# A change to a kernel

A Trainium2 kernel in Tile. Each change is traced through the code before it is run; then its result is given, and at the end why.

## The inputs

From the reference program:

~~~python
D_MODEL = 1024
BATCH = 1
SEQ = 256
DEPTH = 2
GRID_W = 64
CTX_LEN = 256
NORM_EPS = 1e-6
N_MOD = 6
D_RNN = 1024
LRU_HEADS = 16
LRU_BW = D_RNN // LRU_HEADS
LRU_C = 8.0
CONV_W = 4
CONV_LEFT = 2
RET_HEADS = 8
RET_DK = 64
RET_DV = 128
RET_CHUNK = 128
ATT_HEADS = 16
ATT_KV_HEADS = 4
ATT_HD = 64
ATT_WIN = 128
ATT_BLOCK = 128
ROPE_BASE = 10000.0
N_GROUPS = 4
EXPERTS_PER_GROUP = 8
N_EXPERTS = N_GROUPS * EXPERTS_PER_GROUP
TOP_K = 2
D_EXPERT = 512
MOE_BLOCK = 128
N_BRANCHES = 3
IN_SPLITS = (D_RNN, D_RNN, RET_HEADS * RET_DK, RET_HEADS * RET_DK, RET_HEADS * RET_DV,
             RET_HEADS * RET_DV, ATT_HEADS * ATT_HD, ATT_KV_HEADS * ATT_HD, ATT_KV_HEADS * ATT_HD,
             N_BRANCHES * D_MODEL)
D_IN = sum(IN_SPLITS)
CTX_STATE_PARTS = (0, 3, 4, 7, 8)
kernel_name = 'hybrid_lru_retention_swa_hmoe_dit'
~~~

The reference program's inputs, by name, type and shape:

~~~text
x: float32 [1, 256, 1024]
c: float32 [1, 1024]
ctx: float32 [1, 256, 1024]
c_ctx: float32 [1024]
w_mod: float32 [2, 1024, 6144]
b_mod: float32 [2, 6144]
norm1_g: float32 [2, 1024]
norm2_g: float32 [2, 1024]
w_in: float32 [2, 1024, 9728]
lru_conv_w: float32 [2, 4, 1024]
lru_conv_b: float32 [2, 1024]
lru_wa: float32 [2, 2, 16, 64, 64]
lru_ba: float32 [2, 2, 1024]
lru_wx: float32 [2, 2, 16, 64, 64]
lru_bx: float32 [2, 2, 1024]
lru_lambda: float32 [2, 2, 1024]
ret_lambda: float32 [2, 2, 8]
attn_sink: float32 [2, 16]
w_branch_a: float32 [2, 1024, 1024]
w_branch_b: float32 [2, 1024, 1024]
w_branch_c: float32 [2, 1024, 1024]
w_out: float32 [2, 1024, 1024]
router_group_w: float32 [2, 1024, 4]
router_group_b: float32 [2, 4]
router_expert_w: float32 [2, 1024, 32]
router_expert_b: float32 [2, 32]
expert_w_gate: float32 [2, 32, 1024, 512]
expert_w_up: float32 [2, 32, 1024, 512]
expert_w_down: float32 [2, 32, 512, 1024]
final_norm_g: float32 [1024]
~~~

## The kernel

This version passes the check below. Parts that the changes do not touch are left out, as marked.

~~~python
import collections
import math
from contextlib import ExitStack
import numpy as np
import concourse.bass as bass
import concourse.tile as tile
from concourse import mybir
from concourse._compat import with_exitstack
F32 = mybir.dt.float32
F32R = mybir.dt.float32r
I32 = mybir.dt.int32
AF = mybir.ActivationFunctionType
ALU = mybir.AluOpType
AX = mybir.AxisListType
P = 128
D = 1024
KT = D // P
SEG = 256
DEPTH = 2
EPS = 1e-6
D_IN = 9728
C_AX, C_AY, C_BQ, C_BK, C_BV, C_BG, C_CQ, C_CK, C_CV, C_GATE = (
    0, 1024, 2048, 2560, 3072, 4096, 5120, 6144, 6400, 6656)
NE = 32
DE = 512
CAP = 64
NEG = -1e30
RET_ORDER = [[[], [], [], [], ["k0", "q0", "v0", "g0", "v1", "g1", "k1", "q1", "v2", "g2", "v3", "g3"]],
             [["k0"], ["v0"], ["v1"], ["v2"], ["k1", "q0", "g0", "q1", "g1", "g2", "v3", "g3"]]]
RET_ORDER = [[[(s[0], int(s[1])) for s in part] for part in parts] for parts in RET_ORDER]
def _const_table():
    f32 = np.float32
    cols, at = [], {}
    def put(name, a):
        a = np.asarray(a, f32).reshape(P, -1)
        at[name] = (sum(c.shape[1] for c in cols), a.shape[1])
        cols.append(a)
    def inv(dim):
        return (f32(10000.0) ** (-(np.arange(0, dim, 2, dtype=f32) / f32(dim)))).astype(f32)
    pos = np.arange(SEG, dtype=f32)
    p = np.arange(P)
    dd = p % 64
    row, col = np.floor(pos / 64).astype(f32), (pos % 64).astype(f32)
    base = np.where((dd < 32)[:, None], row[None, :], col[None, :]).astype(f32)
    def rot(half):
        r = np.zeros((P, P), f32)
        for m in range(P):
            if m % (2 * half) < half:
                r[m + half, m] = -1.0
            else:
                r[m - half, m] = 1.0
        return r
# ... lines 53 to 70 left out
def body(ctx: ExitStack, tc: tile.TileContext, A, cst, at, out):
    nc = tc.nc
    sb = ctx.enter_context(tc.tile_pool(name="sb", bufs=1))
    psp = ctx.enter_context(tc.tile_pool(name="psp", bufs=8, space=bass.MemoryType.PSUM))
    BUFS = {"uT": 4, "yhl": 4, "y32": 2, "mg": 2, "raw": 2, "ws": 6, "dc": 1, "t4": 7, "t2": 11, "da": 1}
    SIZE = {"uT": 2048, "yhl": 2048, "y32": 2048, "mg": 2048, "raw": 2048, "ws": 1024, "dc": 2048, "t4": 1024,
            "t2": 512, "da": 640}
    cnt = [0]
    def T(tag, shape, dt=F32, name=None):
        cnt[0] += 1
        n = int(np.prod(shape[1:]))
        if tag in BUFS:
            assert n <= SIZE[tag], (tag, shape)
            return sb.tile(list(shape), dt, tag=tag, bufs=BUFS[tag], name=f"{name or tag}_{cnt[0]}",
                           padded_shape=[P, *shape[1:]] if shape[0] != P else None)
        return sb.tile(list(shape), dt, tag=tag, name=f"{name or tag}_{cnt[0]}")
    def S(shape, dt=F32, name="sm", bufs=2):
        cnt[0] += 1
        return sb.tile(list(shape), dt, tag=name, bufs=bufs, name=f"{name}_{cnt[0]}")
    def PS(shape, name="ps"):
        cnt[0] += 1
        return psp.tile(list(shape), F32, tag="ps", bufs=8, name=f"{name}_{cnt[0]}")
    act, dve, pool, pe = nc.scalar, nc.vector, nc.gpsimd, nc.tensor
    NCOL, NDR, NDA = cst.shape[1], at["cosa"][0], at["id"][0]
    cs = sb.tile([P, NCOL - NDA], F32, tag="cst", name="cst")
    nc.sync.dma_start(cs, cst[:, NDA:])
    dcs = {}
    def load_tables():
        dcs["r"] = T("dc", [P, NDR], name="dcr")
        nc.sync.dma_start(dcs["r"], cst[:, :NDR])
        dcs["a"] = T("da", [P, at["am"][0] - NDR], name="dca")
        nc.sync.dma_start(dcs["a"], cst[:, NDR:at["am"][0]])
    def load_mask():
        am = T("t2", [P, 2, P], name="am")
        nc.sync.dma_start(am, cst[:, at["am"][0]:NDA].rearrange("p (t n) -> p t n", t=2))
        dve.tensor_copy(amr, am)
    def C(name):
        o, n = at[name]
        if o >= NDA:
            return cs[:, o - NDA:o - NDA + n]
        return dcs["r"][:, o:o + n] if o < NDR else dcs["a"][:, o - NDR:o - NDR + n]
    amr = sb.tile([P, 2, P], F32R, tag="amr", name="amr")
    ident = C("id")
    identr = sb.tile([P, P], F32R, tag="identr", name="identr")
    dve.tensor_copy(identr, ident)
    ones = sb.tile([P, P], F32, tag="ones", name="ones")
    dve.memset(ones, 1.0)
    mhalf = sb.tile([P, 16], F32, tag="mhalf", name="mhalf")
    dve.memset(mhalf, -0.5)
    def rsqrt(dst, src, scale, n):
        pool.tensor_scalar(dst, src, scale, EPS, op0=ALU.mult, op1=ALU.add)
        pool.tensor_tensor(dst, dst, mhalf[:, :n].rearrange("p (a b) -> p a b", b=dst.shape[2])
                           if len(dst.shape) == 3 else mhalf[:, :n], op=ALU.pow)
    hd = tc.dram_tile([SEG, D], F32, name="h_dram")
    def src_rows(L, t):
        if L == 0:
            return A["ctx"][0, t * P:(t + 1) * P] if t < 2 else A["x"][0, (t - 2) * P:(t - 1) * P]
        return hd[(t - 2) * P:(t - 1) * P]
    class Dense:
        def __init__(self, seq):
            self.seq, self.at, self.raws, self.parts = seq, 0, {}, {}
        def load(self, upto):
            for i in range(len(self.raws), min(upto + 1, len(self.seq))):
                w2d, c0 = self.seq[i]
                self.raws[i] = T("raw", [P, 8, 256])
                nc.sync.dma_start(self.raws[i], w2d[:, c0:c0 + 256].rearrange("(k p) n -> p k n", p=P))
        def split(self, upto):
            for i in range(len(self.parts), min(upto + 1, len(self.seq))):
                self.load(i)
                raw, his, los = self.raws[i], [], []
                for kh in range(2):
                    hi = T("ws", [P, 4, 256], F32R, name="whi")
                    lo = T("ws", [P, 4, 256], F32R, name="wlo")
                    act.copy(hi, raw[:, 4 * kh:4 * kh + 4])
                    dve.tensor_sub(lo, raw[:, 4 * kh:4 * kh + 4], hi.bitcast(F32))
                    his.append(hi)
                    los.append(lo)
                self.parts[i] = his, los
        def ahead(self):
            self.load(self.at + 1)
            self.split(self.at)
        def step(self):
            i = self.at
            self.at += 1
            self.split(i)
            self.load(i + 2)
            self.split(i + 1)
            return self.parts[i]
        def T(self, x, n0, n1):
            xhi, xlo = x
            his, los = self.step()
            ps = [PS([P, n1 - n0], "pT") for _ in range(2)]
            for kh in range(2):
                for j in range(2):
                    for k in range(4):
                        kk = 4 * kh + k
                        wh, wl = his[kh][:, k, j * P:(j + 1) * P], los[kh][:, k, j * P:(j + 1) * P]
                        pe.matmul(ps[j], wh, xhi(kk)[:, n0:n1], start=kk == 0, stop=False)
                        pe.matmul(ps[j], wh, xlo(kk)[:, n0:n1], start=False, stop=False)
                        pe.matmul(ps[j], wl, xhi(kk)[:, n0:n1], start=False, stop=kk == 7)
                    tick()
            return ps
        def first(self, x):
# ... lines 174 to 176 left out
            for kh in range(2):
# ... lines 178 to 180 left out
                for c in range(2):
                    hi = T("ws", [P, 4, 256], F32R, name="whi")
                    lo = T("ws", [P, 4, 256], F32R, name="wlo")
                    act.copy(hi, self.raws[c][:, 4 * kh:4 * kh + 4])
                    dve.tensor_sub(lo, self.raws[c][:, 4 * kh:4 * kh + 4], hi.bitcast(F32))
                    parts.append((hi, lo))
                if kh:
                    self.at = 2
# ... lines 189 to 203 left out
        def N(self, x, t0, t1):
# ... lines 205 to 207 left out
            for b in range(t0 // 2, t1 // 2):
                ps = PS([P, 2, 256], "pN")
                for i in range(2):
# ... lines 211 to 217 left out
                    tick()
                res.append(ps)
            return res
    def dense_list(L):
        w, seq = A["w_in"][L], []
        at_ = {"k": C_BK, "q": C_BQ, "v": C_BV, "g": C_BG}
        for c in range(5):
            if c < 4:
                seq += [(w, C_AX + 256 * c), (w, C_AY + 256 * c)]
            seq += [(w, at_[op] + 256 * i) for op, i in RET_ORDER[L][c]]
        def br(x, nm):
            return [s for dc in range(4) for s in ((w, C_GATE + D * x + 256 * dc), (A[nm][L], 256 * dc))]
        def cq(g):
            return [(w, C_CQ + 256 * g)]
# ... lines 232 to 236 left out
    sT = sb.tile([P, 8, 32], F32, tag="sT", name="sT")
# ... lines 238 to 245 left out
    hs = {}
    for t in range(4):
        hs[t] = T("t4", [P, D], name="h0")
        nc.sync.dma_start(hs[t], src_rows(0, t))
    def load_mod0(i, half, kq, tag):
        w = T(tag, [P, 4, 512], name="wmod")
        nc.sync.dma_start(w, A["w_mod"][0, :, i * D + 512 * half:i * D + 512 * half + 512]
                          .rearrange("(p k) n -> p k n", k=8)[:, 4 * kq:4 * kq + 4])
        return w
    def load_mod(L, i, kq, tag):
        w = T(tag, [P, 2, D], name="wmod")
        nc.sync.dma_start(w, A["w_mod"][L, :, i * D:(i + 1) * D]
                          .rearrange("(p k) n -> p k n", k=8)[:, 2 * kq:2 * kq + 2])
        return w
    def load_bias(L, i):
        bt = T("t2", [P, SEG], name="bmod")
        pool.memset(bt, 0.0)
        for m in range(2):
            src = A["b_mod"][L, i * D:(i + 1) * D]
            if L == 0 and i < 2:
                nc.sync.dma_start(bt[m::32, :].rearrange("g (h n) -> g h n", h=2),
                                  src.rearrange("(h g n) -> g h n", h=2, g=4))
            else:
                nc.sync.dma_start(bt[m::32, :], src.rearrange("(g n) -> g n", g=4))
        return bt
    wmod, bmod = {}, {}
    rows, lam_all = [T("t2", [96, P], name="rows") for _ in range(DEPTH)], T("t2", [P, 64], name="lam")
    sinkb = sb.tile([P, 32], F32, tag="sinkb", name="sinkb")
    def load_small(n):
        if n == 2:
            for dst, nm in ((lam_all[:, 32:64], "ret_lambda"), (sinkb, "attn_sink")):
                nc.sync.dma_start(dst, bass.AP(tensor=A[nm].tensor, offset=A[nm].offset, ap=[[0, P], [1, 32]]))
            return
        L = 0 if n < 2 else 1
        for o, nr, nm in (((0, 8, "norm1_g"), (8, 32, "lru_conv_w"), (40, 8, "lru_conv_b")) if n == 0 else
                          ((48, 16, "lru_ba"), (64, 16, "lru_bx"), (80, 16, "lru_lambda")) if n == 1 else
                          ((0, 8, "norm1_g"), (8, 32, "lru_conv_w"), (40, 8, "lru_conv_b"), (48, 16, "lru_ba"),
                           (64, 16, "lru_bx"), (80, 16, "lru_lambda"))):
            src = A[nm][L] if len(A[nm].shape) == 2 else A[nm][L].rearrange("j d -> (j d)")
            nc.sync.dma_start(rows[L][o:o + nr, :], src.rearrange("(r c) -> r c", c=P))
# ... lines 286 to 295 left out
    def vectors(L):
        ps = PS([P, 96])
        pe.transpose(ps, rows[L], ident[:96, :96])
        vt = sb.tile([P, 96], F32, tag=f"vec{L}", name=f"vec{L}")
        dve.tensor_copy(vt, ps)
        dve.tensor_scalar(vt[:, 48:80], vt[:, 48:80], 0.5, None, op0=ALU.mult)
        dve.tensor_copy(lam_all[:, 16 * L:16 * L + 16], vt[:, 80:96])
        vec.append(vt)
    sp = sb.tile([P, 64], F32, tag="sp", name="sp")
    spm = sb.tile([P, 2, 32], F32, tag="spm", name="spm")
    nsp = sb.tile([P, 32], F32, tag="nsp", name="nsp")
    def softplus():
        mx, ab, kf, r, e, w = (T("t2", [P, 64], name=f"spx{i}") for i in range(6))
        ki = T("t2", [P, 64], I32, name="spi")
        MAGIC = 12582912.0
# ... lines 311 to 364 left out
    def mod_half(half):
# ... lines 366 to 373 left out
        for i in (1, 0):
# ... lines 375 to 380 left out
            dve.tensor_copy(modT[0][i][:, :, 4 * half:4 * half + 4].rearrange("p m g -> p g m"),
                            pt.rearrange("p (g x) -> p g x", g=4)[:, :, 0:2])
    def bcast(dst, dram_row):
        nc.sync.dma_start(dst, bass.AP(tensor=dram_row.tensor, offset=dram_row.offset, ap=[[0, P], [1, D]]))
    soon, pend, fills, ticks, rate = collections.deque(), collections.deque(), [iter(())], [0], [1.0]
    def tick():
        ticks[0] += 1
        while soon:
            soon.popleft()()
        for _ in range(int(ticks[0] * rate[0]) - int((ticks[0] - 1) * rate[0])):
            if pend:
                pend.popleft()()
        if ticks[0] % 4:
            next(fills[0], None)
    def drain():
        while soon:
            soon.popleft()()
        while pend:
            pend.popleft()()
    def staged(units, step):
        rows = collections.defaultdict(list)
        for u, stages in enumerate(units):
            for off, order, fn in stages:
                rows[u * step + off].append((order, u, fn))
        return [[f for _, _, f in sorted(rows[n], key=lambda r: r[:2])] for n in range(min(rows), max(rows) + 1)]
    def push(rows):
        for fs in rows:
            pend.append(lambda fs=fs: [f() for f in fs])
    def split(dst_hi, dst_lo, src):
        act.copy(dst_hi, src)
        dve.tensor_sub(dst_lo, src, dst_hi.bitcast(F32))
# ... lines 412 to 414 left out
        def rest():
            pr = PS([P, SEG], "prot")
            pe.matmul(pr, C("rot" + kind), x[:, SEG:], start=True, stop=True)
            tmp = T("t2", [P, SEG], name="rtmp")
            dve.tensor_mul(tmp, pr, C("sin" + kind))
            dve.tensor_mul(x[:, SEG:], x[:, SEG:], C("cos" + kind))
            dve.tensor_add(x[:, SEG:], x[:, SEG:], tmp)
            if then:
                then(x)
        soon.append(rest)
        return x
    def rms_scale(x, junk):
        ss = S([P, 1], name="ss", bufs=4)
        act.activation(junk, x, AF.Square, accum_out=ss)
        rs = S([P, 1], name="rs", bufs=4)
        rsqrt(rs, ss, 1.0 / D, 1)
        return rs
    def norm1(L, hs):
        xs = {}
        xt = [T("uT", [P, 2, D], name="xn") for _ in range(2)]
# ... lines 435 to 464 left out
        def modulate(half, n):
            if early:
                mod_half(half)
            s1, ck = modT[L][0], slice(4 * half, 4 * half + n)
            dve.scalar_tensor_tensor(a1[:, :, ck], modT[L][1][:, :, ck], 1.0, vt[:, None, ck].to_broadcast([P, 2, n]),
                                     op0=ALU.add, op1=ALU.mult)
            for k in range(4 * half, 4 * half + n):
                u = us[k] if early else T("t2", [P, 4, P], name="u")
                act.activation(u[:, 0:2], us[k][:, 0:2], AF.Identity, scale=a1[:, 1, k:k + 1], bias=s1[:, 1, k:k + 1])
                dve.tensor_scalar(u[:, 2:4], us[k][:, 2:4], a1[:, 0, k:k + 1], s1[:, 0, k:k + 1],
                                  op0=ALU.mult, op1=ALU.add)
                split(hi[k // 4][:, k % 4], lo[k // 4][:, k % 4], u.rearrange("p t n -> p (t n)"))
# ... lines 477 to 483 left out
    def load_lru_w(L, c):
        wb = lru_w[L, c] = T("t4", [P, 2, 4, P], name="lruw")
        ms = pool.memset(wb, 0.0)
        if L and c == 0:
            tc.keep_in_program_order(ms)
        for di in range(2):
            for ty, nm in enumerate(("lru_wa", "lru_wx")):
                for par in range(2):
                    nc.sync.dma_start(
                        wb[64 * par:64 * par + 64, :, 2 * di + ty, 64 * par:64 * par + 64],
                        A[nm][L, di, 4 * c + par:4 * c + 4:2].rearrange("k i j -> i k j"))
    def lru(L, dn, u, q0, between):
        vt = vec[L]
        y = [T("y32", [P, 4, 512], name="ya") for _ in range(2)]
        for c in range(4):
            lru_block(L, dn, u, q0, vt, y, c)
            between(c)
        return y
# ... lines 502 to 505 left out
        px, py = dn.first(x) if dn.at == 0 and q0 == 0 else (dn.T(x, 0, 512), None)
# ... lines 507 to 537 left out
        py = py or dn.T(x, q0, 512)
# ... lines 539 to 549 left out
        def root():
            act.activation(st["T"], st["T"], AF.Sqrt, scale=-1.0)
# ... lines 552 to 575 left out
    def retention(L, dn, x, q0):
# ... lines 577 to 597 left out
        def score(h, jt):
            d, r = H[h], slice(64 * (h % 2), 64 * (h % 2) + 64)
            if jt == 0:
                d["sA"] = T("t2" if L else "t4", [P, 2, 512 - q0], name="rsA")
            ps = PS([P, 512], "prs")
            pe.matmul(ps[:, q0:], d["k"][r, jt * P:(jt + 1) * P], d["q"][r, q0:], start=True, stop=True)
            o = P - P * jt
            dve.tensor_mul(d["sA"][:, jt].rearrange("p (s n) -> p s n", n=SEG),
                           ps.rearrange("p (s n) -> p s n", s=2)[:, s0:], d["tab"][:, s0:, o:o + SEG])
        def score_lat(h):
            d, r = H[h], slice(64 * (h % 2), 64 * (h % 2) + 64)
            sB = d["sB"] = T("t2", [P, 2, SEG], name="rsB")
            ps = PS([P, 2, SEG], "prs2")
            for jt in range(2):
                pe.matmul(ps[:, jt], d["k"][r, SEG + jt * P:SEG + (jt + 1) * P], d["q"][r, SEG:], start=True, stop=True)
            for jt in range(2):
                o = P - P * jt
                dve.tensor_mul(sB[:, jt], ps[:, jt], d["tab"][:, 0, o:o + SEG])
        def value(h, ts):
            d, hh = H[h], h % 2
            if "py" not in d:
                d["py"] = PS([P, 4, P], "pry")
            for t in ts:
                ops = [(d["sA"][:, jt, (t - t0) * P:(t - t0 + 1) * P], jt) for jt in range(2)]
                if t >= 2:
                    ops += [(d["sB"][:, jt, (t - 2) * P:(t - 1) * P], 2 + jt) for jt in range(2)]
                for n, (sc, kt) in enumerate(ops):
                    pe.matmul(d["py"][:, t], sc, d["v"][:, kt, hh * P:(hh + 1) * P], start=n == 0, stop=n == len(ops) - 1)
# ... lines 626 to 639 left out
        def put(h):
            d, hh = H[h], h % 2
            if "y" not in st:
                st["y"] = [T("y32", [P, 4, 512], name="yb") for _ in range(2)]
            pt = PS([P, 4, P], "pryT")
            for t in range(t0, 4):
                pe.transpose(pt[:, t], d["sg"][:, t - t0, hh * P:(hh + 1) * P], ident)
            act.activation(st["y"][h // 4][:, h % 4, q0:], pt[:, t0:].rearrange("p t n -> p (t n)"), AF.Copy, scale=0.5)
# ... lines 648 to 652 left out
        K, Q, V = {}, {}, {}
        def keys(c):
            pk = dn.T(x, 0, 512)
            kt = T("t4", [P, 2, 512], name="rk2") if L else [T("t2", [P, 512], name="rk") for _ in range(2)]
            for i in range(2):
                K[2 * c + i] = rope_T(pk[i], 0.125, 0, "r", "rk", dst=kt[:, i] if L else kt[i])
        def queries(c):
            pq = dn.T(x, q0, 512)
            for i in range(2):
                Q[2 * c + i] = rope_T(pq[i], 1.0, q0, "r", "rq")
        def values(pr):
            V[pr] = T("t4", [P, 4, 256], name="rv")
            for b, ps in enumerate(dn.N(x, 0, 4)):
                act.copy(V[pr][:, 2 * b:2 * b + 2], ps)
        def gates(pr):
            sg = T("t2", [P, 2, 256], name="rg") if L else T("t4", [P, 4, 256], name="rg")
            for b, ps in enumerate(dn.N(x, t0, 4)):
                o = sg[:, 2 * b:2 * b + 2]
                act.activation(o, ps, AF.Tanh, scale=0.5)
                dve.scalar_tensor_tensor(o, o, 1.0, ps, op0=ALU.add, op1=ALU.mult)
            for hh in range(2):
                H[2 * pr + hh].update(k=K[pr], q=Q[pr], v=V[pr], sg=sg)
            n = 6 if pr else 7
            push(rows[:n] if pr < 3 else rows)
            del rows[:n]
        run = {"k": keys, "q": queries, "v": values, "g": gates}
        def early(c):
            for op, i in RET_ORDER[L][c]:
                run[op](i)
        def late(steps):
            for n, (op, i) in enumerate(RET_ORDER[L][4]):
                run[op](i)
                if n == (5 if L else 1):
                    push(steps)
            return st
        return early, late
    def attention(L, dn, x, q0):
        t0 = q0 // P
        pk = dn.T(x, 0, 512)
        ks, ys, Q = [], {}, [None] * 4
# ... lines 693 to 733 left out
        def scale(d, ts):
            nt, pr, e = len(ts), d["p"], d["e"]
            dve.tensor_add(e[:, :nt], e[:, :nt], d["s"][:, :nt])
            dve.reciprocal(e[:, :nt], e[:, :nt])
            for i in range(nt):
                n = 512 // nt
                dve.tensor_scalar(pr[:, i * n:(i + 1) * n], pr[:, i * n:(i + 1) * n], e[:, i:i + 1], None, op0=ALU.mult)
        def flip(d, on_act):
            pt = PS([P, 4, P], "pat")
            for j in range(4):
                pe.transpose(pt[:, j], d["p"][:, j * P:(j + 1) * P], ident)
            d["pT"] = T("t2", [P, 4, P], name="apT")
            if on_act:
                act.copy(d["pT"], pt)
            else:
                dve.tensor_copy(d["pT"], pt)
        def value(G, pTs, g, hg):
            if hg == 0:
                G["py"] = PS([P, 4, P], "pay")
            nk = len(pTs[0])
            for kt in range(nk):
                for i in range(2):
                    pe.matmul(G["py"][64 * i:64 * i + 64, hg], v[:, kt, g * 64:g * 64 + 64], pTs[i][kt],
                              start=kt == 0, stop=kt == nk - 1, tile_position=(0, 64 * i))
# ... lines 758 to 771 left out
        def unit(d, g, hg, ts, more):
            units.append([(0, 0, lambda: score(d, g, hg, ts)), (1, 3, lambda: scale(d, ts)),
                          (2, 2, lambda n=len(units): flip(d, n % 2 == 0))] + more)
        for g in range(4):
            for s in range(q0 // SEG, 2):
                G = {}
                for hg in range(4):
                    ds = [{} for _ in range(1 if s == 0 else 2)]
                    def val(G=G, ds=ds, g=g, hg=hg, s=s):
                        value(G, [[ds[0]["pT"][:, 2 * i + kt] for kt in range(2)] for i in range(2)] if s == 0
                              else [[d["pT"][:, kt] for kt in range(4)] for d in ds], g, hg)
                    for i, d in enumerate(ds):
                        more = []
                        if i == len(ds) - 1:
                            more = [(3, 1, val)]
                            if hg == 3:
                                more.append((4, 4, lambda a=(G, g, s): put(*a)))
                        unit(d, g, hg, (0, 1) if s == 0 else (2 + i,), more)
        rows = staged(units, 1)
        per = 7 if q0 else 11
        def parts(qr, res):
            q = T("t4", [P, 2, 512], F32R, name="aq2")
            for hh in range(2):
                r, o = slice(64 * hh, 64 * hh + 64), slice(64 - 64 * hh, 128 - 64 * hh)
                act.copy(q[r, hh, q0:], qr[r, q0:])
                dve.tensor_sub(q[o, hh, q0:], qr[r, q0:], q[r, hh, q0:].bitcast(F32))
            res.append(q)
        def query(g):
            pq = dn.T(x, q0, 512)
            Q[g] = []
            for i in range(2):
                rope_T(pq[i], 0.125, q0, "a", "aq", lambda qr: parts(qr, Q[g]))
            push(rows[per * g:per * g + per] if g < 3 else rows[per * g:])
        return ys, query
    def split_y(y, q0, tag="yhl"):
        res = {}
        def part(k):
            if not res.get(k // 4):
                res[k // 4] = [T(tag[k // 4] if isinstance(tag, tuple) else tag, [P, 4, 512], F32R, name="y" + nm)
                               for nm in ("hi", "lo")]
            hi, lo = res[k // 4]
            yy = y() if callable(y) else y
            tc.keep_in_program_order(act.copy(hi[:, k % 4, q0:], yy[k // 4][:, k % 4, q0:]))
            dve.tensor_sub(lo[:, k % 4, q0:], yy[k // 4][:, k % 4, q0:], hi[:, k % 4, q0:].bitcast(F32))
        get = (lambda k: res[k // 4][0][:, k % 4]), (lambda k: res[k // 4][1][:, k % 4])
        return get, [[lambda k=k: part(k), lambda k=k: part(k + 1)] for k in range(0, 8, 2)]
    def gate(dn, u, q0):
        ths = []
        for p in dn.T(u, q0, 512):
            th = T("t2", [P, 512 - q0], name="gth")
            act.activation(th, p, AF.Tanh, scale=0.5)
            ths.append(th)
        return ths
    def product(x, dc, dn, y, ths, q0, mg):
        pb = dn.T(y, q0, 512)
        for j in range(2):
            d = 2 * dc + j
            dst = mg[d // 4][:, d % 4, q0:]
            if x == 0:
                dve.scalar_tensor_tensor(dst, ths[j], 1.0, pb[j], op0=ALU.add, op1=ALU.mult)
            else:
                dve.scalar_tensor_tensor(ths[j], ths[j], 1.0, pb[j], op0=ALU.add, op1=ALU.mult)
                dve.tensor_add(dst, dst, ths[j])
    def by_block(v):
        return v.rearrange("p (k q) -> p q k", k=8)
    def out_proj(L, dn, mm, q0, ex):
        t0 = q0 // P
        m2 = T("mg", [P, 2, D], name="mod2")
        for m in range(2 if L == 0 else 1):
            bcast(m2[:, m], mod_d[L][2][m])
        a2 = T("mg", [P, 2, D], name="a2")
        g2 = T("t4", [P, D], name="g2")
        bcast(g2, A["norm2_g"][L])
        for m in range(2 if L == 0 else 1):
            bcast(a2[:, m], mod_d[L][4][m])
            dve.scalar_tensor_tensor(a2[:, m], a2[:, m], 1.0, g2, op0=ALU.add, op1=ALU.mult)
        hs, vs, ss = {}, {}, S([P, 4, 4], name="vss", bufs=1)
        for t in range(t0, 4):
            hs[t] = T("t4", [P, D], name="h")
            nc.sync.dma_start(hs[t], src_rows(L, t))
        if L == 0:
            v01 = T("uT", [P, 2, D], name="v01")
            vs = {t: v01[:, t] for t in range(2)}
        vs.update((t, T("t4", [P, D], name="v")) for t in (2, 3))
        for nch in range(4):
            ps = dn.N(mm, t0, 4)
            if nch < 2:
                ex.load((7 if nch else 3) if L else (5 if nch else 1))
            for b in range(t0 // 2, 2):
                for i in range(2):
                    t = 2 * b + i
                    tmp = T("t2", [P, 256], name="otmp")
                    cc = slice(256 * nch, 256 * nch + 256)
                    dve.scalar_tensor_tensor(tmp, ps[b - t0 // 2][:, i], 0.5, m2[:, 1 - b, cc], op0=ALU.mult, op1=ALU.mult)
                    dve.tensor_add(hs[t][:, cc], hs[t][:, cc], tmp)
                    q = slice(32 * nch, 32 * nch + 32)
                    dve.tensor_mul(by_block(vs[t])[:, q], hs[t][:, cc].rearrange("p (q k) -> p q k", k=8),
                                   a2[:, 1 - b, cc].rearrange("p (q k) -> p q k", k=8))
                    act.activation(tmp, hs[t][:, cc], AF.Square, accum_out=ss[:, t, nch:nch + 1])
        return hs, vs, ss
    def onehot(R, qd, NTL):
        OH = T("ws", [P, NTL, 4, CAP], F32R, name="OH")
        dve.tensor_tensor(OH, C("io")[:, None, None, :].to_broadcast([P, NTL, 4, CAP]),
                          R[:, :, 4 * qd:4 * qd + 4].unsqueeze(3).to_broadcast([P, NTL, 4, CAP]), op=ALU.is_equal)
        return OH
    def norm2_router(L, vs, ss, q0, ex):
        t0 = q0 // P
        NTL = 4 - t0
        s2, s2n = T("raw", [P, 2, D], name="s2"), T("raw", [P, 2, D], name="s2n")
        for m in range(2 if L == 0 else 1):
            bcast(s2n[:, m], mod_d[L][3][m])
            pool.tensor_copy(by_block(s2[:, m]), s2n[:, m].rearrange("p (q k) -> p q k", k=8))
        da = T("da", [P, 288 + NTL * NE], name="rt")
        wr = da[:, :288].rearrange("p (k n) -> p k n", k=8)
        R = da[:, 288:288 + NTL * NE].rearrange("p (t n) -> p t n", t=NTL)
        W2 = S([P, NTL, NE, 2], F32R, name="W2", bufs=1)
        nc.sync.dma_start(wr[:, :, 0:4], A["router_group_w"][L].rearrange("(p k) n -> p k n", p=P))
        nc.sync.dma_start(wr[:, :, 4:36], A["router_expert_w"][L].rearrange("(p k) n -> p k n", p=P))
        br = S([P, 36], name="br", bufs=1)
        for o, n, nm in ((0, 4, "router_group_b"), (4, 32, "router_expert_b")):
            s = A[nm][L]
            nc.sync.dma_start(br[:, o:o + n], bass.AP(tensor=s.tensor, offset=s.offset, ap=[[0, P], [1, n]]))
        ex.load(10 if L else 8)
        vh = [T("uT", [P, 2, D], F32R, name="vhi") for _ in range(NTL // 2)]
        vl = [T("uT", [P, 2, D], F32R, name="vlo") for _ in range(NTL // 2)]
        lg = T("t2", [P, NTL, 36], name="lg")
        def part(tl, eng):
            hi, lo, v = vh[tl // 2][:, tl % 2], vl[tl // 2][:, tl % 2], vs[t0 + tl]
            tc.keep_in_program_order(act.copy(hi, v))
            tc.keep_in_program_order(eng.tensor_sub(lo, v, hi.bitcast(F32)))
# ... lines 902 to 909 left out
        for b in range(NTL // 2):
            vT = {}
            for tl in (2 * b, 2 * b + 1):
                for kh in range(2):
# ... lines 914 to 917 left out
                    vT[tl, kh] = T("t2", [P, 4, P], name="vT")
                    (dve.tensor_copy if kh and t0 + tl > 1 else act.copy)(vT[tl, kh], ps)
            for tl in (2 * b, 2 * b + 1):
                for k in range(8):
# ... lines 922 to 926 left out
        def t3(n, name, tag=None):
            return T("t2", [P, NTL, n], name=name) if tag else S([P, NTL, n], name=name, bufs=1)
        def first_max(val, n, name):
            mx = t3(1, name + "m")
            dve.tensor_reduce(mx, val, axis=AX.X, op=ALU.max)
            eq = t3(n, name + "e")
            dve.tensor_tensor(eq, val, mx.to_broadcast([P, NTL, n]), op=ALU.is_equal)
            cand = t3(n, name + "c")
            io = C("io")[:, None, :n].to_broadcast([P, NTL, n])
            dve.scalar_tensor_tensor(cand, eq, -1000.0, io, op0=ALU.mult, op1=ALU.add)
            mn = t3(1, name + "n")
            dve.tensor_reduce(mn, cand, axis=AX.X, op=ALU.min)
            dve.tensor_tensor(eq, cand, mn.to_broadcast([P, NTL, n]), op=ALU.is_equal)
            return eq, mx
# ... lines 941 to 956 left out
        M = T("t2", [P, NTL + 1, NE], name="M")
# ... lines 958 to 966 left out
        OH = onehot(R, 0, NTL)
        RT = T("t2", [NE, NTL, P], F32R, name="RT")
# ... lines 969 to 989 left out
        W = t3(NE, "Wf", 1)
# ... lines 991 to 997 left out
        dve.tensor_scalar(nb, ct, float(CAP), None, op0=ALU.is_gt)
# ... lines 999 to 1007 left out
        dve.tensor_scalar(ov, R, float(CAP), None, op0=ALU.is_gt)
        V = t3(NE, "V", 1)
        dve.tensor_add(V, R, bs[:, None, :].to_broadcast([P, NTL, NE]))
        dve.tensor_mul(V, V, ov)
        V12 = S([P, NTL, 2], name="V12", bufs=1)
        for i, Mx in enumerate((M1, M2)):
            dve.tensor_mul(Wt, V, Mx)
            dve.tensor_reduce(V12[:, :, i:i + 1], Wt, axis=AX.X, op=ALU.add)
        w12 = S([P, NTL, 2], name="w12", bufs=1)
        dve.tensor_copy(w12[:, :, 0:1], w1)
        dve.tensor_copy(w12[:, :, 1:2], w2)
        ni = S([1, 1], I32, name="ni", bufs=1)
        dve.tensor_copy(ni, en[0:1, NE - 1:NE])
        return dict(OH=OH, vh=vh, vl=vl, R=R, RT=RT, W2=W2, V12=V12, w12=w12, en=en, ni=ni, NTL=NTL, t0=t0)
    class Experts:
        def __init__(self, L, slots):
            self.L, self.slots, self.tiles = L, slots, []
            self.again = [t for t in slots if t[-1] != "*"]
            order = []
            for p in range(NE // 2):
                order += [(p, "gate"), (p, "up")]
                if p % (NE // 4):
                    order.append((p - 1, "down"))
                if (p + 1) % (NE // 4) == 0:
                    order.append((p, "down"))
            self.seq = [(2 * p + g, kind, kh) for p, kind in order for kh in range(2) for g in range(2)]
        def tag(self, i):
            n = len(self.slots)
            return self.slots[i].strip("*") if i < n else self.again[(i - n) % len(self.again)]
        def load(self, n):
            for i in range(len(self.tiles), min(n, len(self.seq))):
                e, kind, kh = self.seq[i]
                src = A["expert_w_" + kind][self.L, e].rearrange("(p k) n -> p k n", p=P)
                tag, ks = self.tag(i), []
                nt = 2 if tag in ("ws", "t4") else 1
                per = src.shape[1] // 2 // nt
                for t in range(nt):
                    w = T(tag, [P, per, src.shape[2]], name="we")
                    k0 = per * (nt * kh + t)
                    nc.sync.dma_start(w, src[:, k0:k0 + per])
                    ks += [w[:, k] for k in range(per)]
                self.tiles.append(ks)
        def get(self, e0, kind):
            i = self.seq.index((e0, kind, 0))
            self.load(i + 4)
            return [self.tiles[i + g] + self.tiles[i + 2 + g] for g in range(2)]
    def swiglu(pg, pu, wsl, n):
        th = T("t2", [P, DE], name="mth")
        act.activation(th[:n], pg[:n], AF.Tanh, scale=0.5)
        dve.scalar_tensor_tensor(th[:n], th[:n], 1.0, pg[:n], op0=ALU.add, op1=ALU.mult)
        hh = T("t2", [P, DE], name="mh")
        dve.scalar_tensor_tensor(hh[:n].rearrange("p (f q) -> p q f", f=4), th[:n].rearrange("p (q f) -> p q f", f=4),
                                 wsl[:n], pu[:n].rearrange("p (q f) -> p q f", f=4), op0=ALU.mult, op1=ALU.mult)
        return hh
    def moe(L, r, ex, hs):
        NTL, t0 = r["NTL"], r["t0"]
        vh, vl, R, RT, W2 = r["vh"], r["vl"], r["R"], r["RT"], r["W2"]
        acc, NP = [], NE // 2
        keep = tc.keep_in_program_order
        def mm(*a, **k):
            keep(pe.matmul(*a, **k))
        if L:
            m5 = [T("t4", [P, D], name="mod5") for _ in range(NTL // 2)]
            for m in range(NTL // 2):
                bcast(m5[m], mod_d[L][5][m])
        ex.load(len(ex.slots))
        OHs, xTs, sels, sl, hTs, ys = {}, {}, {}, {}, {}, {}
        def select(p):
            sels[p] = T("t2", [NE, 2, CAP], F32R, name="sel")
            dve.tensor_copy(sels[p], ident[:NE, 2 * p:2 * p + 2].unsqueeze(2).to_broadcast([NE, 2, CAP]))
        def gather(qd, kh):
            if kh == 0:
                OHs[qd] = r["OH"] if qd == 0 else onehot(R, qd, NTL)
                xTs[qd] = []
            OHf = OHs[qd].rearrange("p t e s -> p t (e s)")
            xT = T("ws", [P, 4, 256], name="xT")
            xTs[qd].append(xT)
            for kp in (2 * kh, 2 * kh + 1):
                ps = PS([P, 2, 256], "pxT")
                for i in range(2):
                    k = 2 * kp + i
                    n = 0
                    for tl in range(NTL):
                        for vv in (vh, vl):
                            mm(ps[:, i], vv[tl // 2][:, tl % 2, k * P:(k + 1) * P], OHf[:, tl],
                                      start=n == 0, stop=n == 2 * NTL - 1)
                            n += 1
                (act.copy if kp % 2 else dve.tensor_copy)(xT[:, 2 * (kp % 2):2 * (kp % 2) + 2], ps)
        def slots(p):
# ... lines 1097 to 1107 left out
            OHT = T("t2", [P, NTL * P], F32R, name="OHT")
            dve.tensor_scalar(OHT, prb, C("ip"), None, op0=ALU.is_equal)
            sl[p] = wsl, OHT
        def into(p):
            xT, pgu = xTs[p // 2], []
            for kind in ("gate", "up"):
                wts = ex.get(2 * p, kind)
                ps = PS([P, DE], "p" + kind)
                for k in range(8):
                    if p == 0 and kind == "gate" and k == 4:
                        gather(0, 1)
                    for g in range(2):
                        o = p % 2 * P + 64 * g
                        mm(ps[64 * g:64 * g + 64], xT[k // 4][:, k % 4, o:o + 64],
                                  wts[g][k], start=k == 0, stop=k == 7, tile_position=(0, 64 * g))
                pgu.append(ps)
            if p == 0:
                slots(0)
            hTs[p] = swiglu(*pgu, sl[p][0], P)
        def flip(p):
            pt = PS([P, 4, P], "phT")
            for f in range(4):
                keep(pe.transpose(pt[:, f], hTs[p][:, f * P:(f + 1) * P], ident))
            hTs[p] = T("t2", [P, 4, P], name="hT")
            act.copy(hTs[p], pt)
        def down(p):
            wts, hT = ex.get(2 * p, "down"), hTs.pop(p)
            yh, yl = T("t4", [P, D], F32R, name="myh"), T("t4", [P, D], F32R, name="myl")
            ys[p] = yh, yl
            for half in range(2):
                cc = slice(512 * half, 512 * half + 512)
                pd = PS([P, 512], "pdn")
                for f in range(4):
                    for g in range(2):
                        mm(pd[64 * g:64 * g + 64], hT[:, f, 64 * g:64 * g + 64], wts[g][f][:, cc],
                                  start=f == 0, stop=f == 3, tile_position=(0, 64 * g))
                rows_out(yh[:, cc], yl[:, cc], pd, cc, P)
        def rows_out(yh, yl, pd, cc, n):
            y = pd
            if L:
                y = T("t2", [n, 512], name="my")
                dve.tensor_mul(y, pd, m5[0][:n, cc])
            act.copy(yh, y)
            dve.tensor_sub(yl, y, yh.bitcast(F32))
        def combine(p):
            (yh, yl), OHT = ys.pop(p), sl.pop(p)[1]
            last = p >= NP - 2 and not L
            if p == NP - 2 and not L:
                for tl in range(NTL):
                    a, h = acc[tl // 2][:, tl % 2], hs[t0 + tl]
                    dve.tensor_mul(a, a, m5[1 if t0 + tl < 2 else 0])
                    dve.tensor_add(h, h, a)
            if not acc and not L:
                acc.extend(T("mg", [P, 2, D], name="acc") for _ in range(NTL // 2))
            for half in range(2):
                cc = slice(512 * half, 512 * half + 512)
                for tl in range(NTL):
                    ps = PS([P, 512], "pcb")
                    mm(ps, OHT[:, tl * P:(tl + 1) * P], yh[:, cc], start=True, stop=False)
                    mm(ps, OHT[:, tl * P:(tl + 1) * P], yl[:, cc], start=False, stop=True)
                    if L:
                        h = hs[t0 + tl][:, cc]
                        dve.tensor_add(h, h, ps)
                        continue
                    dst = acc[tl // 2][:, tl % 2, cc]
                    if last:
                        h = hs[t0 + tl][:, cc]
                        dve.tensor_mul(dst, ps, m5[1 if t0 + tl < 2 else 0][:, cc])
                        (pool if tl < NTL // 2 else dve).tensor_add(h, h, dst)
                    elif p == 0:
                        dve.tensor_copy(dst, ps)
                    else:
                        dve.tensor_add(dst, dst, ps)
        gather(0, 0)
        select(0)
        for p in range(NP):
            if p == NP - 2 and L == 0:
                m5 = [T("ws", [P, D], name="mod5") for _ in range(NTL // 2)]
                for m in range(NTL // 2):
                    bcast(m5[m], mod_d[L][5][m])
            if p == NP // 2:
                down(p - 1)
                combine(p - 1)
                ex.load(12 * p + 4)
                moe_rest(L, r, [hs[t0 + tl] if L else acc[tl // 2][:, tl % 2] for tl in range(NTL)], rows_out)
                gather(p // 2, 0)
                gather(p // 2, 1)
                select(p)
                slots(p)
            if p + 1 < NP and p + 1 != NP // 2:
                select(p + 1)
            into(p)
            if p % (NP // 2):
                down(p - 1)
            flip(p)
            if p + 1 < NP and p + 1 != NP // 2:
                if p % 2:
                    gather((p + 1) // 2, 0)
                    gather((p + 1) // 2, 1)
                slots(p + 1)
            if p % (NP // 2):
                combine(p - 1)
        down(NP - 1)
        combine(NP - 1)
    def moe_rest(L, r, dsts, rows_out):
        NTL, vh, vl, V12, w12 = r["NTL"], r["vh"], r["vl"], r["V12"], r["w12"]
        base = S([P, 1], name="base", bufs=1)
        dve.memset(base, 0.0)
        nblk = nc.values_load(r["ni"][0:1, 0:1], min_val=0, max_val=NTL * P * 2 // CAP)
        with tc.For_i(0, nblk, 1):
            ef = S([P, NE], name="ef", bufs=1)
            dve.tensor_scalar(ef, r["en"], float(CAP), base, op0=ALU.mult, op1=ALU.is_le)
            e1 = S([P, 1], name="e1f", bufs=1)
            dve.tensor_reduce(e1, ef, axis=AX.X, op=ALU.add)
            ei = S([1, 1], I32, name="ei", bufs=1)
            dve.tensor_scalar(ei, e1[0:1], float(NE - 1), None, op0=ALU.min)
            ev = nc.sync.value_load(ei[0:1, 0:1], min_val=0, max_val=NE - 1)
            vb = S([P, NTL, 2], name="vb", bufs=1)
            dve.tensor_scalar(vb, V12, base, None, op0=ALU.subtract)
            oh = [T("t2", [P, NTL, CAP], name="xoh") for _ in range(2)]
# ... lines 1228 to 1231 left out
            for i in range(2):
                for tl in range(NTL):
                    pe.matmul(pw[:, 0:1], oh[i][:, tl], w12[:, tl, i:i + 1], start=i + tl == 0,
                              stop=i == 1 and tl == NTL - 1)
            wsl = S([CAP, 1], name="xwsl", bufs=1)
            dve.tensor_scalar(wsl, pw[:, 0:1], 0.5, None, op0=ALU.mult)
# ... lines 1238 to 1243 left out
            OHT = T("t2", [CAP, NTL, P], F32R, name="xOHT")
# ... lines 1245 to 1256 left out
            for kind in ("gate", "up"):
                ps = PS([CAP, DE], "xp" + kind)
                for kq in range(4):
                    w = T("ws", [P, 2, DE], name="xw")
                    nc.sync.dma_start(w, A["expert_w_" + kind][L, bass.ds(ev, 1)]
                                      .rearrange("a (p k) n -> p (a k) n", p=P)[:, 2 * kq:2 * kq + 2])
                    for k in range(2):
                        pe.matmul(ps, xT[:, 2 * kq + k], w[:, k], start=kq + k == 0, stop=kq == 3 and k == 1)
                pgu[kind] = ps
            hh = swiglu(pgu["gate"], pgu["up"], wsl, CAP)
# ... lines 1267 to 1270 left out
            act.copy(hT, pt)
            wd = [T("ws", [P, D], name="xwd") for _ in range(4)]
            for f in range(4):
                nc.sync.dma_start(wd[f], A["expert_w_down"][L, bass.ds(ev, 1)]
                                  .rearrange("a (p k) n -> p (a k) n", p=P)[:, f])
            yh, yl = T("t4", [CAP, D], F32R, name="xyh"), T("t4", [CAP, D], F32R, name="xyl")
            for half in range(2):
                cc = slice(512 * half, 512 * half + 512)
# ... lines 1279 to 1291 left out
    def mod_steps():
        for L, i in [(0, 2), (0, 4), (0, 3), (0, 5)] + [(1, i) for i in range(6)]:
            yield from mod_vec(L, i)
    fills[0] = mod_steps()
    for L in range(DEPTH):
        q0 = 0 if L == 0 else SEG
        dn = dns[L]
        if L == 0:
            load_lru_w(0, 0)
        u = norm1(L, hs)
        if L:
            dn.split(0)
# ... lines 1304 to 1312 left out
        for _ in fills[0]:
            pass
        mg = [T("mg", [P, 4, 512], name="mg") for _ in range(2)]
        for dc in range(4):
            product(0, dc, dn, ya, gate(dn, u, q0), q0, mg)
        drain()
        yb, steps = split_y(yb["y"], q0)
# ... lines 1320 to 1323 left out
        query(1)
        for dc in range(4):
            product(1, dc, dn, yb, gate(dn, u, q0), q0, mg)
            if dc < 2:
                query(dc + 2)
        rate[0] = 1.0
        drain()
        yc, steps = split_y(yc["y"], q0)
        push(steps)
        mm, steps = split_y(mg, q0, ("y32", "uT"))
        for dc in range(4):
            ths = gate(dn, u, q0)
            drain()
            product(2, dc, dn, yc, ths, q0, mg)
            if dc:
                push(steps[:2] if dc == 1 else steps[dc:dc + 1])
        drain()
        if L == 0:
            ex = Experts(L, ["dc"] + ["yhl"] * 4 + ["y32"] * 2 + ["ws*", "raw", "mg*", "mg*", "raw", "t4*"])
        else:
            ex = Experts(L, ["uT"] * 2 + ["dc"] + ["yhl"] * 4 + ["y32"] * 2 + ["ws*"] + ["raw"] * 2 + ["mg", "mg", "t4*"])
        hs, vs, ss = out_proj(L, dn, mm, q0, ex)
        r = norm2_router(L, vs, ss, q0, ex)
        if L == 1:
            fg = T("t4", [P, D], name="fg")
            bcast(fg, A["final_norm_g"])
        moe(L, r, ex, hs)
        if L == 0:
            for t in (2, 3):
                nc.sync.dma_start(src_rows(1, t), hs[t])
            dns[1].load(1)
    halves, fs = [slice(512 * n, 512 * n + 512) for n in range(2)], S([P, 2, 2], name="fss", bufs=1)
    for n, cc in enumerate(halves):
        for t in (2, 3):
            junk = T("t2", [P, 512], name="junk")
            act.activation(junk, hs[t][:, cc], AF.Square, accum_out=fs[:, t - 2, n:n + 1])
    for t in (2, 3):
        rs, rt = S([P, 1], name="ss", bufs=4), S([P, 1], name="rs", bufs=4)
        dve.tensor_reduce(rs, fs[:, t - 2], axis=AX.X, op=ALU.add)
        rsqrt(rt, rs, 1.0 / D, 1)
        for cc in halves:
            dve.scalar_tensor_tensor(hs[t][:, cc], hs[t][:, cc], rt, fg[:, cc], op0=ALU.mult, op1=ALU.mult)
            nc.sync.dma_start(out[0, (t - 2) * P:(t - 1) * P, cc], hs[t][:, cc])
_INS = ['x', 'c', 'ctx', 'c_ctx', 'w_mod', 'b_mod', 'norm1_g', 'norm2_g', 'w_in', 'lru_conv_w', 'lru_conv_b',
        'lru_wa', 'lru_ba', 'lru_wx', 'lru_bx', 'lru_lambda', 'ret_lambda', 'attn_sink', 'w_branch_a',
        'w_branch_b', 'w_branch_c', 'w_out', 'router_group_w', 'router_group_b', 'router_expert_w',
        'router_expert_b', 'expert_w_gate', 'expert_w_up', 'expert_w_down', 'final_norm_g']
def kernel(**inputs):
    import numpy as _np
# ... lines 1373 to 1378 left out
    for name in _INS:
        a = _np.ascontiguousarray(inputs[name])
        arrays[f"in_{name}_dram"] = a
        aps[name] = nc.dram_tensor(f"in_{name}_dram", a.shape, _mybir.dt.from_np(a.dtype), kind="ExternalInput").ap()
    table, at = _const_table()
    arrays["in_const_dram"] = table
    cst = nc.dram_tensor("in_const_dram", table.shape, _mybir.dt.from_np(table.dtype), kind="ExternalInput").ap()
    out = nc.dram_tensor("out_0_dram", (1, SEG, D), F32, kind="ExternalOutput").ap()
# ... lines 1387 to 1391 left out
~~~

## The check

Each version is built for the chip and then run in the instruction-level simulator with its race detector on. The run must end, and the outputs must be finite and agree with the reference within bounds. A version can fail by a data race, a semaphore race, a deadlock, NaN or inf, wrong values, a read of memory that it has not written, or a refusal by the build. The simulator fills memory that was never written with NaN and refuses most reads of bytes that still belong to an earlier tile. Tile gives a tile its slot at its first write; tiles of one tag take their slots in the order in which the code first writes them, while other ready work may be reordered; a deadlock over slots is found when the kernel is built.

## Change 1, to the kernel above

~~~diff
--- before.py
+++ after.py
@@ -122,6 +122,7 @@
         pool.tensor_tensor(dst, dst, mhalf[:, :n].rearrange("p (a b) -> p a b", b=dst.shape[2])
                            if len(dst.shape) == 3 else mhalf[:, :n], op=ALU.pow)
     hd = tc.dram_tile([SEG, D], F32, name="h_dram")
+    hx = tc.dram_tile([2 * SEG, D], F32, name="h_mid_dram")
     def src_rows(L, t):
         if L == 0:
             return A["ctx"][0, t * P:(t + 1) * P] if t < 2 else A["x"][0, (t - 2) * P:(t - 1) * P]
@@ -870,7 +871,7 @@
                     act.activation(tmp, hs[t][:, cc], AF.Square, accum_out=ss[:, t, nch:nch + 1])
         return hs, vs, ss
     def onehot(R, qd, NTL):
-        OH = T("ws", [P, NTL, 4, CAP], F32R, name="OH")
+        OH = T("ws" if NTL > 2 else "t2", [P, NTL, 4, CAP], F32R, name="OH")
         dve.tensor_tensor(OH, C("io")[:, None, None, :].to_broadcast([P, NTL, 4, CAP]),
                           R[:, :, 4 * qd:4 * qd + 4].unsqueeze(3).to_broadcast([P, NTL, 4, CAP]), op=ALU.is_equal)
         return OH
@@ -1022,7 +1023,6 @@
     class Experts:
         def __init__(self, L, slots):
             self.L, self.slots, self.tiles = L, slots, []
-            self.again = [t for t in slots if t[-1] != "*"]
             order = []
             for p in range(NE // 2):
                 order += [(p, "gate"), (p, "up")]
@@ -1031,14 +1031,17 @@
                 if (p + 1) % (NE // 4) == 0:
                     order.append((p, "down"))
             self.seq = [(2 * p + g, kind, kh) for p, kind in order for kh in range(2) for g in range(2)]
-        def tag(self, i):
-            n = len(self.slots)
-            return self.slots[i].strip("*") if i < n else self.again[(i - n) % len(self.again)]
+            self.tags, ring = [], collections.deque(slots)
+            for i in range(len(self.seq)):
+                t = ring.popleft()
+                self.tags.append(t.strip("*+"))
+                if t[-1] != "*" and not (t[-1] == "+" and i >= 140):
+                    ring.append(t)
         def load(self, n):
             for i in range(len(self.tiles), min(n, len(self.seq))):
                 e, kind, kh = self.seq[i]
                 src = A["expert_w_" + kind][self.L, e].rearrange("(p k) n -> p k n", p=P)
-                tag, ks = self.tag(i), []
+                tag, ks = self.tags[i], []
                 nt = 2 if tag in ("ws", "t4") else 1
                 per = src.shape[1] // 2 // nt
                 for t in range(nt):
@@ -1070,6 +1073,9 @@
             m5 = [T("t4", [P, D], name="mod5") for _ in range(NTL // 2)]
             for m in range(NTL // 2):
                 bcast(m5[m], mod_d[L][5][m])
+        else:
+            for t in range(4):
+                nc.sync.dma_start(hx[t * P:(t + 1) * P], hs[t])
         ex.load(len(ex.slots))
         OHs, xTs, sels, sl, hTs, ys = {}, {}, {}, {}, {}, {}
         def select(p):
@@ -1180,11 +1186,18 @@
                         dve.tensor_add(dst, dst, ps)
         gather(0, 0)
         select(0)
+        fg = None
         for p in range(NP):
+            if p == NP - 1 and L:
+                fg = T("t4", [P, D], name="fg")
+                bcast(fg, A["final_norm_g"])
             if p == NP - 2 and L == 0:
                 m5 = [T("ws", [P, D], name="mod5") for _ in range(NTL // 2)]
                 for m in range(NTL // 2):
                     bcast(m5[m], mod_d[L][5][m])
+                for t in range(4):
+                    hs[t] = T("t4", [P, D], name="h")
+                    nc.sync.dma_start(hs[t], hx[t * P:(t + 1) * P])
             if p == NP // 2:
                 down(p - 1)
                 combine(p - 1)
@@ -1209,6 +1222,7 @@
                 combine(p - 1)
         down(NP - 1)
         combine(NP - 1)
+        return fg
     def moe_rest(L, r, dsts, rows_out):
         NTL, vh, vl, V12, w12 = r["NTL"], r["vh"], r["vl"], r["V12"], r["w12"]
         base = S([P, 1], name="base", bufs=1)
@@ -1339,15 +1353,12 @@
                 push(steps[:2] if dc == 1 else steps[dc:dc + 1])
         drain()
         if L == 0:
-            ex = Experts(L, ["dc"] + ["yhl"] * 4 + ["y32"] * 2 + ["ws*", "raw", "mg*", "mg*", "raw", "t4*"])
+            ex = Experts(L, ["dc"] + ["yhl"] * 4 + ["y32"] * 2 + ["ws*", "raw", "mg*", "mg*", "raw", "t4+", "t4+"])
         else:
-            ex = Experts(L, ["uT"] * 2 + ["dc"] + ["yhl"] * 4 + ["y32"] * 2 + ["ws*"] + ["raw"] * 2 + ["mg", "mg", "t4*"])
+            ex = Experts(L, ["uT"] * 2 + ["dc"] + ["yhl"] * 4 + ["y32"] * 2 + ["ws"] + ["raw"] * 2 + ["mg", "mg", "t4+"])
         hs, vs, ss = out_proj(L, dn, mm, q0, ex)
         r = norm2_router(L, vs, ss, q0, ex)
-        if L == 1:
-            fg = T("t4", [P, D], name="fg")
-            bcast(fg, A["final_norm_g"])
-        moe(L, r, ex, hs)
+        fg = moe(L, r, ex, hs)
         if L == 0:
             for t in (2, 3):
                 nc.sync.dma_start(src_rows(1, t), hs[t])
~~~

### Trace

1. The diff, in order.
   - New DRAM tile `hx`, [512, 1024] F32.
   - `onehot`: tag `ws` becomes `t2` when NTL is 2 (layer 1).
   - `Experts`: `again` and `tag(i)` give way to a precomputed `self.tags` from a ring. `*` drops an entry after its first use; `+` drops it when used at i >= 140.
   - `moe`, L=0: four stores `hs[t]` to `hx` at the start.
   - `moe` at p=14, L=0: four new `t4` tiles are loaded from `hx` into `hs`.
   - `moe` at p=15, L=1: `fg` in `t4`, broadcast from `final_norm_g`; `moe` returns `fg`. The earlier `fg` load before `moe` goes.
   - Slot lists: L=0 ends in `"t4+", "t4+"`; in L=1 `ws*` becomes `ws` and `t4*` becomes `t4+`.

2. `hx` bounds and producers. For t=0..3 the rows are t*128 to (t+1)*128, at most 512, which is the height. At L=0, q0=0 and t0=0, so `out_proj` fills `hs` for 0..3. The last write to each `hs[t]` is `dve.tensor_add(hs[t][:, cc], ...)` at nch=3, before `moe`. All four row blocks are written before the reload. Does anything order the reload after the store? The Trainium skill says that two DMAs on one queue are not ordered in completion, so the semaphore must come from tracking. `hx` is a `tc.dram_tile`, whose accesses enter the dependency history, and Tile emits the wait. The same tracking makes the first write of the next tenant of each `t4` slot wait for the store that reads `hs`.

3. Who uses `hs` between store and reload at L=0? `combine` reads it only when `p >= NP - 2` or `p == NP - 2`. `moe_rest` gets `acc` at L=0. `combine(14)` is called in trip p=15 and `combine(15)` after the loop; the reload sits in trip 14. The closures index the same dictionary at call time, and the main loop's later `src_rows(1, t)` store uses the same mutated dictionary. No old `hs` tile is read after its release.

4. The sequence of expert loads. There are 16*3 groups of four, 192 entries. Groups: p0 has 0,1; p in 1..7 has 3p-1, 3p, 3p+1; group 23 is down(7); p8 has 24,25; p12 has 35,36,37; the last is 47. At p=8, `ex.load(12*8+4)` is 100, exactly through group 24. The call order of `get` (gate, up, then down of p-1) matches the sequence.

5. Ring at L=0. The list has 1+4+2+1+1+2+1+2 = 14 entries. Trip one is i=0..13, with t4 at 12 and 13. `ws*` and two `mg*` are dropped, leaving 11. So t4 falls at 23,24, then 34,35, ... 133,134, then 144,145, where both are dropped. Entries 144,145 lie in group 36, up of p12, read in `into(12)`. The remaining ring has 9 entries: dc 1, yhl 4, y32 2, raw 2, each matching its number of slots. A group needs four tiles at once, which 9 distinct slots give.

6. `t4` tiles live in code order at L=0, limit 7. In `out_proj`: `g2` 1, `hs` 4, `v` 2, which is 7 and unchanged. At the `moe` start, `hs` dies with the stores and `v` with the router, and `ex.load(14)` writes two entries of two tiles: 4. These are i=12,13, group 3, read in `into(1)`. `down(0)` follows with `yh`, `yl`: at most 6. In a middle trip, a down group holding both t4 entries is 4 plus `yh`,`yl` 2 = 6. At p=8, `moe_rest` adds `xyh`,`xyl` with no t4 weight outstanding (89,90 are in group 22). From p=14: 4 `hs` + 2 = 6.

7. Could the reload tiles starve earlier ones into a cycle? First writes within a tag follow code order, so 144,145 and `yh`,`yl` of p=12 come before them and are released by instructions written earlier. The code order itself fits in the slots, so no `t4` cycle arises.

8. Ring at L=1: 2+1+4+2+1+2+2+1 = 15 entries, period 15. t4 falls at 14, 29, ... 134, 149; 149 is dropped, in group 37 (down(11)), read in trip 12. `t4` live: `hs` 2, `m5` 1, weights 2, `yh`,`yl` 2 = 7, exactly the limit. With `fg` added this would be 8, but `fg` is written at p=15, when no t4 weight remains: 2+1+1+2 = 6. During `moe_rest`, 104 is not yet loaded: 3+2 = 5.

9. `ws` at L=1, 6 slots. Ring use falls at 9, 24, ... 84, 99, 114 and on. Entry 99 is loaded by `ex.load(100)` just before the dynamic loop and read after it in `into(8)`, so two `ws` tiles stay live across `moe_rest`. Does the loop then still fit? The printed peak is `wd`, four tiles at once: 2+4 = 6. The `xw` tiles come singly before. The quarter-3 `xT` pair died in `into(7)`, and the pair for quarter 4 comes after the loop. The builder of `xT` inside the loop is left out; it is last read by gate and up, before `wd`. The count reaches the limit without passing it. Outside the loop: 2 `xT` + 2 weights = 4.

10. Tile sizes. Gate or up with nt=2: per = 8//2//2 = 2, [P,2,512] = 1024. Down: per = 1, [P,1,1024] = 1024. Both fit `ws` and `t4`. For nt=1 they are 2048, the size of the other tags. k0 = per*(nt*kh+t) covers 0,2,4,6 or 0..3.

11. `OH` in `t2` at L=1: 2*4*64 = 512 elements, exactly `SIZE["t2"]`. Lifetime: quarter 0 runs from the router to `slots(1)`, past `gather(0, 1)` in `into(0)`; later ones from their `gather` pair to the second `slots` call after it. At that pair, `t2` holds `RT`, `sel`, two `OHT`, `hT`, `OH`: 6 of 11, and `slots(p+1)` adds a few. None is live in `moe_rest`, since `gather(4, 0)` follows it. The router adds one against layer 1 before; lines there are left out, but the printed names (`lg`, `M`, `RT`, `W`, `V`) leave room.

12. uT at L=1: `vh` and `vl` take 2 of 4, the ring 2. mg: two slots, with `m2` and `a2` dead by then, and `acc` is not made at L=1. raw: `s2`, `s2n` are read in the router, before entries 10 and 11 are loaded in `moe`; at L=0 index 8 likewise lies outside `ex.load(8)`.

13. `fg`: L=0 returns None and is overwritten; L=1 returns the tile, read in the final `scalar_tensor_tensor`. `bcast` fills [P, D] fully. All new DMAs are SBUF to or from DRAM, legal on the sync queue; no new operand touches PSUM.

14. Weighing. The spill through DRAM restores identical values before use, and the slot counts stay at or under their limits. The riskiest new access is the two `ws` tiles held across the dynamic loop at L=1, closed by `wd = [T("ws", [P, D], name="xwd") for _ in range(4)]` making 6 of 6; next is `t4` at 7 of 7, closed by the drop at i >= 140. The residual doubt lies in left-out lines of the router and `moe_rest`. The forecast is a pass.

Verdict before the run: it passes the check (chance of passing: 85 in 100).

### Result

The version deadlocked.

~~~text
DeadlockException: Deadlock detected!
Tile xw_3487_18421 (needed by I-18337, BassTileLoopBlock from kernel.py::1231) is waiting for a slot of tag 'ws' of pool 'sb' (bufs=6); only 2 of that tag's slots are held (by we_3470_18317, we_3471_18319), but this control-flow block can't start until as many are free as its body uses.
Tile we_3551_18668 (needed by I-18669, InstDMACopy from kernel.py::1050) is waiting for a slot of tag 'yhl' of pool 'sb' (bufs=4); all of that tag's slots are held by we_3467_18311, we_3548_18662, we_3549_18664, we_3550_18666.
Tile we_3555_18692 (needed by I-18693, InstDMACopy from kernel.py::1050) is waiting for a slot of tag 'y32' of pool 'sb' (bufs=2); all of that tag's slots are held by we_3468_18313, we_3469_18315.
Tile we_3559_18700 (needed by I-18701, InstDMACopy from kernel.py::1050) is waiting for a slot of tag 'raw' of pool 'sb' (bufs=2); all of that tag's slots are held by we_3528_18586, we_3529_18588.
Tile we_3585_18811 (needed by I-18812, InstDMACopy from kernel.py::1050) is waiting for a slot of tag 'mg' of pool 'sb' (bufs=2); all of that tag's slots are held by we_3530_18590, we_3531_18592.
Tile we_3590_18836 (needed by I-18837, InstDMACopy from kernel.py::1050) is waiting for a slot of tag 'uT' of pool 'sb' (bufs=4); all of that tag's slots are held by vhi_3122_16963, vlo_3123_16964, we_3544_18639, we_3545_18641.
Tile we_3592_18840 (needed by I-18841, InstDMACopy from kernel.py::1050) is waiting for a slot of tag 'dc' of pool 'sb' (bufs=1); all of that tag's slots are held by we_3546_18643.
If the tiles on a line above must be live at the same time, raise bufs= for their tag or give some of them another tag.
  line 1398, in kernel: with _tile.TileContext(nc) as tc:
~~~

## Trying a fix

At layer 1 `xw_3487` is needed by `BassTileLoopBlock`, which cannot start while `we_3470` and `we_3471` hold two of six `ws` slots. The later lines are expert weights, likely stuck behind that block. The change made `ws*` a recurring `ws` at position 9 of a 15-entry ring, so entry 99 = 9 + 6*15 is `ws`. `ex.load(12 * p + 4)` writes entries up to 99 before `moe_rest`, and `into(8)` reads it afterwards. Step 9 counted two held plus four `wd`. But the block reserves its body's slots at entry, and eight `xw` and four `wd` writes can cycle through all six. No recurring `ws` may stand at positions 6 to 9. Position 10 gives 85 and 100, one on each side; position 9 takes `mg`, whose `m2` and `a2` are finished before `ex.load(10)`. Layer 0 has no recurring `ws`.

~~~diff
--- before.py
+++ after.py
@@ -1356,5 +1356,5 @@
             ex = Experts(L, ["dc"] + ["yhl"] * 4 + ["y32"] * 2 + ["ws*", "raw", "mg*", "mg*", "raw", "t4+", "t4+"])
         else:
-            ex = Experts(L, ["uT"] * 2 + ["dc"] + ["yhl"] * 4 + ["y32"] * 2 + ["ws"] + ["raw"] * 2 + ["mg", "mg", "t4+"])
+            ex = Experts(L, ["uT"] * 2 + ["dc"] + ["yhl"] * 4 + ["y32"] * 2 + ["mg", "ws"] + ["raw"] * 2 + ["mg", "t4+"])
         hs, vs, ss = out_proj(L, dn, mm, q0, ex)
         r = norm2_router(L, vs, ss, q0, ex)
~~~

Entries 96 to 99 become `yhl`, `y32`, `y32` and `mg`, so no ring weight holds `ws` at the loop; entry 85 is read in `into(7)`, and entry 100 is first written after the body. `t4` keeps positions 14 to 149. The new risk is `mg` held across the loop, but at layer 0 `acc` already holds both `mg` slots there. Left-out lines, or a second fault after the loop, remain the doubt. Chance of passing: 86 in 100.

The patched version passed the check.

The patched version passed the check; it was not run on a chip. The run bears out that moving the recurring `ws` weight clear of entries 96 to 99 lets the loop block start, so the patch cures the fault for the check. It keeps every part of the change and only reorders the layer-1 list: `ws` moves from entry 9 to 10, the two `raw` from 10 and 11 to 11 and 12, and one `mg` from 12 to 9. How many `ws` slots the body claims was not shown; the message shows only that it is more than four.

## Why change 1 failed

The rule comes from the message: a loop block starts only when as many slots of a tag are free as its body uses, not counting slots that tiles it uses already hold, as `acc` does in `mg` at layer 0. Four free `ws` slots were too few, and the two held ones are released only by `into(8)`, which is written after the block. Before the change, `"ws*"` gave a single `ws` weight, at entry 9, so none was outstanding at the layer-1 loop.

On a chip. The build stops while the instructions are being ordered, so no program exists and nothing reaches a chip.

The trace in hindsight. Step 9 found the exact place: entry 99 loaded by `ex.load(100)`, with two `ws` tiles live across the loop. It then counted "four tiles at once: 2+4 = 6" from `wd` and closed the question. That assumed a dynamic loop draws slots tile by tile, at its live peak. Twelve allocations in the printed lines of the body against six slots should have cast doubt on a fit with no margin, as should the `*` on every `ws` entry in the passing kernel.

Step 7's method, that code order fitting in the slots rules out a cycle, fails for the same reason where a loop block is concerned. Step 14 ranked this access first and repeated the same closing line. The ring and group numbers in steps 4, 5 and 8 recount correctly, and the same arithmetic shows that position 10 in the patched version puts `ws` at 85 and 100, on either side of the loop.

To carry over. When a change lets a prefetched tile stay live across a `tc.For_i`, compare the slots free before the loop with those its body uses under that tag. Where that number is not known, every tile that the body uses under that tag, counted up to the tag's `bufs`, is a safe upper bound (the printed lines of the passing version's body allocate 12 `ws` tiles with six slots). A live peak that only just fits does not show that the block can start.
